# A change to a kernel

A Trainium2 kernel in raw Bass. Each change is traced through the code before it is run; then its result is given, and at the end why.

## The inputs

From the reference program:

~~~python
D_MODEL = 1024
BATCH = 1
SEQ = 1024
DEPTH = 1
SSM_WIDTH = D_MODEL // 2
SSM_GROUP = 16
SSM_GROUPS = SSM_WIDTH // SSM_GROUP
SSM_STATE = 64
SSM_CHUNK_MAX = 512
DT_MIN = 1e-3
DT_MAX = 1e-1
ATTN_HEADS = 8
HEAD_DIM = 64
ATTN_WIDTH = ATTN_HEADS * HEAD_DIM
IDX_HEADS = 8
IDX_DIM = 64
IDX_SCALE = (IDX_HEADS * IDX_DIM) ** -0.5
TOPK_MAX = 256
Q_BLOCK = 128
RMS_EPS = 1e-6
IN_WIDTHS = (
    SSM_WIDTH,
    SSM_WIDTH,
    ATTN_WIDTH,
    HEAD_DIM,
    HEAD_DIM,
    ATTN_WIDTH,
    IDX_HEADS * IDX_DIM,
    IDX_DIM,
    IDX_HEADS,
    D_MODEL,
    D_MODEL,
)
IN_COLS = sum(IN_WIDTHS)
IN_SPLITS = tuple(int(s) for s in np.cumsum(IN_WIDTHS)[:-1])
D_MIX = 2 * D_MODEL
D_ATT = D_MIX // 2
ATT_HEAD_DIM = 64
ATT_HEADS = D_ATT // ATT_HEAD_DIM
ATT_STEPS = 128
DILATIONS = (1, 4, 16)
D_SSM = D_MIX - D_ATT
SSM_HEAD_DIM = 64
SSM_HEADS = D_SSM // SSM_HEAD_DIM
SSM_GROUPS_2 = 2
SSM_STATE_2 = 128
CONV_WIDTH = 4
CHUNK = 128
NORM_EPS = 1e-5
def setup_inputs(seed=0):
    out = dict(first_inputs(seed))
    for name, value in second_inputs(seed + 1).items():
        if name != "x":
            out[name + "_2"] = value
    return out
def setup_inputs(seed=0):
    import zlib
    import numpy as np
    out = dict(_drawn_inputs(seed))
    spreads = {}
    factors = {'norm_g': 8.0,
     'b_mod': 8.0,
     'a_re': 64.0,
     'a_im': 64.0,
     'b_re': 64.0,
     'b_im': 64.0,
     'c_re': 64.0,
     'c_im': 64.0,
     'log_dt': 64.0,
     'b_glu': 50.274,
     'conv_b_2': 3.46,
     'ln_b_2': 2.676}
    for name, (base, spread) in spreads.items():
        noise = np.random.default_rng([zlib.crc32(name.encode()), seed]).standard_normal(out[name].shape)
        drawn = base * np.exp(spread * noise) if base else spread * noise
        out[name] = __import__('jax').numpy.asarray(drawn.astype(out[name].dtype))
    for name, factor in factors.items():
        out[name] = (out[name] * factor).astype(out[name].dtype)
    return out
~~~

## The kernel

This version passes the check below. Parts that the changes do not touch are left out, as marked.

~~~python
from contextlib import ExitStack
import numpy as np
import concourse.bass as bass
from concourse import mybir
F32 = mybir.dt.float32
BF16 = mybir.dt.bfloat16
ALU = mybir.AluOpType
ACT = mybir.ActivationFunctionType
AX_X = mybir.AxisListType.X
P = 128
SEQ = 1024
D = 1024
KD = D // P
NT = SEQ // P
# ... lines 15 to 24 left out
TOPK = 256
IDX_SCALE = 512.0 ** -0.5
# ... lines 27 to 34 left out
BIG = 1.0e30
# ... lines 36 to 41 left out
PI2_B = float(np.float32(0.0019350051879882812))
PI2_C = TWO_PI - PI2_A - PI2_B
SIN_SCALE = 6.2831845
HALF_PI = float(np.float32(np.pi / 2))
# ... lines 46 to 55 left out
CONSTS, NCONST = prefix([
    ("ident", 128), ("tri", 128), ("ones", 128), ("step", 256), ("ahead_fill", 128), ("ahead_big", 128)])
# ... lines 58 to 72 left out
    units[a:a + 16] = [(f"zs{m % 2}", m // 2) for m in range(16)]
    first["zs1"] = a + 1
    return units, first
UNITS, FIRST = unit_plan()
WHOLE = {"small", "qi", "q", "gate0", "gate1"}
SPLIT_LOADS = [n for n in LOADS if n not in WHOLE]
LOW, HIGH = 0, 1
PRODUCTS = ((LOW, HIGH), (HIGH, LOW), (HIGH, HIGH))
WIDE_BANKS = 4
PAIR0 = FIRST["pair0"]
# ... lines 83 to 89 stand in the diff
    return range(start, end)
def unit_bank(u):
    if UNITS[u][0] in ("gb1", "gate0"):
        return 0
    return u % 2 if FIRST["zs0"] <= u < PAIR_END else u % WIDE_BANKS
def bank_before(u):
    for v in range(u - 1, -1, -1):
        if unit_bank(v) == unit_bank(u):
            return v
    return None
def layer_kernel(nc, x, mods, loads, params, consts, rows, alibi, out, x2_dram, gates_dram, q_dram):
    ctx = ExitStack()
    with ctx:
        def sb(name, shape):
            return ctx.enter_context(nc.sbuf_tensor(name, shape, F32))
        def sem(name):
            return ctx.enter_context(nc.semaphore(name))
        W = sb("W", [P, 2, LOADW])
        hT = sb("hT", [P, KD, SEQ])
        arena = sb("arena", [P, 31744])
# ... lines 110 to 112 left out
        ps = ctx.enter_context(nc.psum_tensor("ps", [P, 8, BANK], F32))
        def area(a, n, pattern=None, **k):
            v = arena[:, a:a + n]
            return v.rearrange(pattern, **k) if pattern else v
# ... lines 117 to 121 left out
        def parts(v):
            b = v.bitcast(BF16)
            names = "abc"[:len(v.shape) - 2]
            lead = " ".join(names)
            return b.rearrange(f"p {lead} (n two) -> p {lead} n two", two=2)
        def low(v):
            b = parts(v)
            return b[:, :, LOW] if len(v.shape) == 2 else b[:, :, :, LOW]
        def high(v):
            b = parts(v)
            return b[:, :, HIGH] if len(v.shape) == 2 else b[:, :, :, HIGH]
        def little(n, pattern=None, **k):
            v = small[:, cursor[0]:cursor[0] + n]
# ... lines 135 to 143 stand in the diff
        qT1 = qiT
        gbT = area(0, 8192, "p (f t) -> p f t", f=KD)
        kiT = area(8704, 1024)
        ytile = area(8704, 1024)
        kiT_odd = area(26112, 1024)
        kT1 = area(9728, 1024)
        vw = area(10752, 1024, "p (t c) -> p t c", t=NT)
        U = area(11776, 4096, "p (g c) -> p g c", g=PAIRS)
# ... lines 152 to 157 stand in the diff
        relu_sl = [area(24064 + 1024 * s, 1024) for s in range(2)]
        tmp = [area(28160 + 512 * s, 512) for s in range(4)]
        XR = area(0, 8192, "p (t d) -> p t d", t=NT)
        gate = area(8704, 1024)
        frow = area(9728, 1024)
        bgate = area(24064, 1024)
        BH = area(15872, 1024, "p (r g s q) -> p r g s q", r=2, g=BATCH_PAIRS, s=SUB)
        CE = area(16896, 2048, "p (r g s q) -> p r g s q", r=2, g=BATCH_PAIRS, s=8)
        BT = area(18944, 1024, "p (r g m) -> p r g m", r=2, g=BATCH_PAIRS)
# ... lines 167 to 172 left out
        Z = area(0, 8192, "p (t d) -> p t d", t=NT)
        xs = area(8192, 8192, "p (t d) -> p t d", t=NT)
        mixS = area(8192, 8192, "p (f t) -> p f t", f=KD)
        BTf = area(16384, 2048, "p (g t) -> p g t", g=2)
        CTf = area(18432, 2048, "p (g t) -> p g t", g=2)
        Btok = area(20480, 2048, "p (t g n) -> p t g n", t=NT, g=2)
# ... lines 179 to 188 left out
        YA = area(0, 8192, "p (t d) -> p t d", t=NT)
        pq, pk_high, pk_low = ([area(at_ + 4096 * s, 1024).bitcast(BF16).rearrange("p (h t) -> p h t", h=2)
                                for s in range(2)] for at_ in (16384, 17408, 19456))
        pv_ = [area(18432 + 4096 * s, 1024, "p (t c) -> p t c", t=NT) for s in range(2)]
        mixA = area(16384, 8192, "p (f t) -> p f t", f=KD)
# ... lines 194 to 197 left out
        res = area(0, 8192, "p (t d) -> p t d", t=NT)
# ... lines 199 to 204 left out
        zt = little(1024)
        kT1_odd = zt
        ss = little(8)
        ss2 = little(8)
        ssp = little(64)
        rs = little(8)
        csil = little(8)
        sc1 = little(8)
        shf = little(8)
        gam = little(8)
        half_pi = little(1)
        dts, ard, aid, kk, th, r1, r2 = (little(16) for _ in range(7))
        pw = little(160, "p (r k g) -> p r k g", r=2, k=5)
        coef = little(32, "p (r g) -> p r g", r=2)
        frac = little(16)
        rho = little(16)
        mx = little(8)
        mneg4 = little(4)
        den = little(128)
        rden = little(16)
# ... lines 225 to 230 stand in the diff
        s_con = sem("constants_loaded")
        s_x = [sem(f"x_loaded{h}") for h in range(2)]
        s_modw = [sem(f"modulation_loaded{m}") for m in range(4)]
        s_macc = sem("modulation_summed")
        s_mcol = sem("modulation_turned")
        s_unit = sem("unit_multiplied")
        s_free = sem("unit_evacuated")
        s_v = sem("vector_step")
        s_a = sem("scalar_step")
# ... lines 240 to 246 stand in the diff
        s_high = sem("pair_high_parts")
        s_zero = sem("key_halves_zeroed")
        s_h2 = sem("second_hT_high")
        s_mixh = {n: sem(f"{n}_mix_high") for n in ("ssm", "att")}
        s_csil = sem("silu_c_ready")
        s_ssq = sem("squares_summed")
        s_mean = sem("mean_square_ready")
        s_root = sem("root_ready")
        s_xn = sem("tile_normalised")
        s_xt = sem("tile_transposed")
        s_mod = sem("scale_shift_ready")
        s_htv = sem("hT_written_by_vector")
        s_hta = sem("hT_written_by_scalar")
# ... lines 260 to 262 left out
        s_mask = sem("masks_ready")
# ... lines 264 to 283 left out
        s_spill = [sem(f"gate_stored{i}") for i in range(3)]
# ... lines 285 to 305 left out
        s_nrm = {n: [sem(f"{n}_{w}") for w in ("squares", "mean", "root", "scaled", "transposed", "placed")]
# ... lines 307 to 311 left out
        s_att = [{w: sem(f"att{b}_{w}") for w in ("scores", "biased", "exp", "transposed", "copied", "weighted",
                                                  "read", "yT", "yT_used")} for b in (1, 2)]
        block = ctx.enter_context(nc.Block())
        def unit_end(name):
            return max(u for u, (load, _) in enumerate(UNITS) if load == name) + 1
# ... lines 317 to 321 left out
        def sc_at(i):
            return SC[:, 64 * i * (i + 1):64 * i * (i + 1) + P * (i + 1)]
        def turned(n):
            return n % KD, n // KD
        def mod_weights(m):
            return W[:, m, :] if m < 2 else hT[:, 4 * m - 8:4 * m - 4, :].rearrange("p k t -> p (k t)")
        items1 = [(i, h, i, h) for i in range(NT) for h in range(HEADS1)]
        items2 = [(h, i, i, h) for h in range(HEADS2) for i in range(NT)]
# ... lines 330 to 340 left out
        def _(sp):
            def load(n):
                if n >= 2:
                    sp.wait_ge(s_unit, unit_end(LOADS[n - 2]))
# ... lines 345 to 348 left out
            nc.sync.dma_start(XR0[:, 0:4, :], x[0:512].rearrange("(t p) d -> p t d", p=P)).then_inc(s_x[0], 16)
            nc.sync.dma_start(ck[:], consts).then_inc(s_con, 16)
            nc.sync.dma_start(mod_weights(0), mods[0]).then_inc(s_modw[0], 16)
            nc.sync.dma_start(XR0[:, 4:8, :], x[512:1024].rearrange("(t p) d -> p t d", p=P)).then_inc(s_x[1], 16)
# ... lines 353 to 356 left out
            for n in range(1, len(LOADS)):
# ... lines 358 to 364 left out
                if name == "zb":
                    for slot in range(2):
                        sp.wait_ge(s_qst[slot], 16 * 4)
                    nc.sync.dma_start(qT1.rearrange("p f t -> p (f t)"), q_dram).then_inc(s_qback, 16)
                if name in SPILLED:
                    for u in range(FIRST[name], unit_end(name)):
                        slot, _ = spill_slot(u)
                        at_ = (4 * int(name[2]) + UNITS[u][1] // 2) * SEQ + (UNITS[u][1] % 2) * 512
                        sp.wait_ge(s_free, u + 1)
                        nc.sync.dma_start(gates_dram[int(name[1] == "b"), :, at_:at_ + 512], stage[slot])\
                            .then_inc(s_spill[slot], 16)
        @block.gpsimd
        def _(pool):
            chain = [0]
            def link(ins):
                chain[0] += 1
                ins.then_inc(s_g, 1)
                pool.wait_ge(s_g, chain[0])
            def mult(o, a, b):
                return nc.gpsimd.tensor_tensor(o, a, b, ALU.mult)
            def split(name):
                n = LOADS.index(name)
                pool.wait_ge(s_w[n % 2], 16 * (n // 2 + 1))
                w = W[:, n % 2, :]
                for a in range(0, LOADW, 512):
                    v = w[:, a:a + 512]
                    last = nc.gpsimd.tensor_tensor(low(v), v, high(v), ALU.subtract)
                last.then_inc(s_pack, 1)
                pool.wait_ge(s_pack, SPLIT_LOADS.index(name) + 1)
            nc.gpsimd.memset(kT1[64:128, :], 0.0).then_inc(s_zero, 1)
            nc.gpsimd.memset(kiT[64:128, :], 0.0).then_inc(s_zero, 1)
# ... lines 396 to 403 stand in the diff
                t1, t2 = (area(31368 + 64 * n, 64, "p (g q) -> p g q", g=BATCH_PAIRS) for n in range(2))
                cr = par("cr").rearrange("p (g q) -> p g q", g=PAIRS)[:, gs, :]
                ci = par("ci").rearrange("p (g q) -> p g q", g=PAIRS)[:, gs, :]
                if b:
                    pool.wait_ge(s_yps, b)
                for k in range(5):
                    er = pw[:, 0, k, gs].unsqueeze(2).to_broadcast([P, BATCH_PAIRS, PG])
                    ei = pw[:, 1, k, gs].unsqueeze(2).to_broadcast([P, BATCH_PAIRS, PG])
                    mult(t1, cr, er)
                    link(mult(t2, ci, ei))
                    for half in range(2):
                        rows_, cols = slice(64 * half, 64 * half + 64), slice(PG * half, PG * half + PG)
                        last = nc.gpsimd.tensor_tensor(CE[rows_, 0, :, 3 + k, cols], t1[rows_], t2[rows_], ALU.subtract)
# ... lines 417 to 420 left out
                    for half in range(2):
                        rows_, cols = slice(64 * half, 64 * half + 64), slice(PG * half, PG * half + PG)
                        last = nc.gpsimd.tensor_tensor(CE[rows_, 1, :, 3 + k, cols], t1[rows_], t2[rows_], ALU.subtract)
# ... lines 424 to 428 left out
            def turns(b):
# ... lines 430 to 432 left out
                link(mult(turn, con("step").unsqueeze(1).to_broadcast([P, BATCH_PAIRS, NCH]),
                          frac[:, gs].unsqueeze(2).to_broadcast([P, BATCH_PAIRS, NCH])))
                link(nc.gpsimd.tensor_scalar(sinT, cosT, ROUND, None, ALU.add))
                link(nc.gpsimd.tensor_scalar(sinT, sinT, ROUND, None, ALU.subtract))
                nc.gpsimd.tensor_tensor(sinT, cosT, sinT, ALU.subtract).then_inc(s_turn, 1)
                pool.wait_ge(s_turn, b + 1)
            def gelu_low(b):
                pool.wait_ge(s_ya, b + 1)
                v = yaT[:, b, :]
                nc.gpsimd.tensor_tensor(low(v), v, high(v), ALU.subtract).then_inc(s_yalow, 1)
# ... lines 443 to 454 stand in the diff
            for b, name in ((1, "ga1"), (2, "gb0"), (3, "glu")):
                turns(b)
                output_blocks(b)
                split(name)
                gelu_low(b - 1)
            gelu_low(3)
            split("zb")
            for slot in range(2):
                pool.wait_ge(s_spill[slot], 16 * 8)
            nc.gpsimd.dma_start(mT.rearrange("p f t -> p (f t)"), gates_dram[0]).then_inc(s_back[0], 16)
            for c in range(8):
# ... lines 466 to 471 left out
                nc.gpsimd.tensor_tensor(low(za), za, high(za), ALU.subtract).then_inc(s_comb, 1)
# ... lines 473 to 485 left out
            for slot, times in enumerate((12, 12, 8)):
                pool.wait_ge(s_spill[slot], 16 * times)
            nc.gpsimd.dma_start(gbT.rearrange("p f t -> p (f t)"), gates_dram[1]).then_inc(s_back[1], 16)
            pool.wait_ge(s_att[0]["yT_used"], NT)
# ... lines 490 to 513 left out
            for t in range(NT):
# ... lines 515 to 518 left out
            for m in range(16):
# ... lines 520 to 522 left out
                mult(d, d, cbm[m % 2].unsqueeze(1).to_broadcast([P, 8, CHUNK])).then_inc(s_mt, 1)
# ... lines 524 to 527 left out
            for j in range(8):
                pool.wait_ge(s_free, FIRST[f"pair{j}"] + 8)
                z_ = YA[:, :, j * P:(j + 1) * P]
                t_ = zt.rearrange("p (t c) -> p t c", t=NT)
# ... lines 532 to 536 left out
            pool.wait_ge(s_x2st, 16 * NT)
# ... lines 538 to 542 left out
            for t in range(NT):
                pool.wait_ge(s_ln[5], t + 1)
                nc.gpsimd.dma_start(out[t * P:(t + 1) * P, :], res[:, t, :]).then_inc(s_out, 16)
            pool.wait_ge(s_out, 16 * NT)
        @block.tensor
        def _(pe):
            mm = nc.tensor.matmul
            def operands(name, i):
                whole = name in WHOLE
                w = W[:, LOADS.index(name) % 2, :]
                def weights(steps, k, c0, n):
# ... lines 554 to 561 stand in the diff
                    return KD, [(full, lambda k: csil[:, k:k + 1].to_broadcast([P, P]),
                                 lambda k: weights(KD, k, 0, 512))]
                if name == "small" and i >= 4:
                    return KD, [(slice(j * P, j * P + 72), lambda k, t=4 * (i - 4) + j: acts(hT, k, t * P, P),
                                 lambda k: weights(KD, k, 256, 72)) for j in range(4)]
                if name == "glu":
                    c0 = (i % 2) * 512 + (i // 4) * P
                    h0 = ((i // 2) % 2) * 512
                    return 4, [(full, lambda k: weights(4, k, c0, P), lambda k: acts(yaT, k, h0, 512))]
                if name in ("ao", "bo"):
                    src = zaT if name == "ao" else ybT
                    return 4, [(full, lambda k: weights(4, k, (i // 2) * P, P), lambda k: acts(src, k, half, 512))]
                if name in ("out0", "out1", "zs0", "zs1"):
                    src = mT if name[0] == "o" else hT
                    return KD, [(full, lambda k: acts(src, k, i * P, P), lambda k: weights(KD, k, 0, 512))]
                if name == "dt":
                    return KD, [(slice(t * 16, t * 16 + 16), lambda k, t=t: acts(hT, k, t * P, P),
                                 lambda k: weights(KD, k, 0, 16)) for t in range(NT)]
                if name[:4] == "pair" and i >= 4:
                    return KD, [(slice(j * 256, j * 256 + 256), lambda k, t=2 * (i - 4) + j: acts(hT, k, t * P, P),
                                 lambda k: weights(KD, k, 256, 256)) for j in range(2)]
# ... lines 583 to 586 left out
                return KD, [(full, lambda k: weights(KD, k, (i // 2) * P, P), lambda k: acts(hT, k, half, 512))]
            def unit(u, share=None):
                name, i = UNITS[u]
                n = LOADS.index(name)
                whole = name in WHOLE
                if i == 0 and share != 1:
                    if whole:
# ... lines 594 to 609 left out
                for (cols, lhs, rhs), span in spans:
# ... lines 611 to 613 left out
                    for k in span:
                        left, right = lhs(k), rhs(k)
                        o = ps[:, unit_bank(u), cols]
                        if whole:
# ... lines 618 to 622 left out
                if share != 0:
                    last.then_inc(s_unit, 1)
            def units(name):
                for u in range(FIRST[name], unit_end(name)):
# ... lines 627 to 640 left out
            def attention(sems, items, groups, q_of, k_of, v_of, tiles, filler=None, extra=None):
                pending = []
                def weigh(pend):
                    n, g, b0, nb = pend
                    outer, inner, i, _ = items[n]
# ... lines 646 to 653 left out
                for n in range(len(items) + 1):
                    if n < len(items):
# ... lines 656 to 660 left out
                        for a in range(0, keys, BANK):
                            e = min(a + BANK, keys)
                            for m, k in enumerate(keys_of_part):
# ... lines 664 to 685 left out
            def turn_input(n):
# ... lines 687 to 689 left out
                if n >= 6:
                    pe.wait_ge(s_hta if n % 2 else s_htv, (n - 6) // 2 + 1)
                for j in range(4):
                    last = nc.tensor.transpose(ps[:, 2 + n % 6, j * P:(j + 1) * P],
                                               XR0[:, 4 * half + j, k * P:(k + 1) * P], ident)
# ... lines 695 to 698 left out
            for m in range(4):
                pe.wait_ge(s_macc, m + 1)
                for ct in range(4):
                    last = mm(ps[:, 0, 4 * m + ct:4 * m + ct + 1], mod_sum[m][:, ct * P:(ct + 1) * P], ones[:, 0:1],
# ... lines 703 to 706 left out
            pe.wait_ge(s_htv, 8)
            pe.wait_ge(s_hta, 8)
# ... lines 709 to 711 left out
            pe.wait_ge(s_free, unit_end("qi"))
            n = 0
            for i in range(2, NT):
                for h in range(HEADS1):
                    if n >= 2:
                        pe.wait_ge(s_ixr, n - 1)
                    keys = P * (i + 1)
                    for a in range(0, keys, BANK):
                        e = min(a + BANK, keys)
                        last = mm(ps[:, 4 + 2 * (n % 2) + a // BANK, 0:e - a], qiT[:, h // 2, i * P:(i + 1) * P],
                                  (kiT_odd if h % 2 else kiT)[:, a:e], start=True, stop=True)
                    last.then_inc(s_ixs, 1)
                    if n < 40 and n % 5 in (1, 3):
# ... lines 725 to 731 stand in the diff
                for u in beside(b, 0):
                    unit(u)
                pe.wait_ge(s_bh, b + 1)
                pe.wait_ge(s_bhg, 2 * (b + 1))
                if b:
                    pe.wait_ge(s_ysm, b)
                for r in range(2):
                    for g in range(BATCH_PAIRS):
                        nc.tensor.transpose(ps[:, 4 + r, g * P:(g + 1) * P],
# ... lines 741 to 773 left out
            pe.wait_ge(s_free, unit_end("ao"))
# ... lines 775 to 798 left out
            pe.wait_ge(s_yblow, NT)
# ... lines 800 to 806 left out
            def turn_channels(ct):
# ... lines 808 to 811 left out
                for t in range(NT):
# ... lines 813 to 823 left out
            mm(ps[:, 7, 128:256], ones, adt, start=True, stop=True).then_inc(s_cum, 1)
            def decay_rows(m):
# ... lines 826 to 828 left out
                for h in range(8):
                    a = adt[:, c * 16 + g * 8 + h:c * 16 + g * 8 + h + 1].to_broadcast([P, P])
# ... lines 831 to 858 left out
            for u in range(FIRST["pair0"] + 2, unit_end("pair0")):
# ... lines 860 to 864 left out
            pe.wait_ge(s_free, unit_end("pair0"))
# ... lines 866 to 882 left out
        def _(act):
            A = nc.scalar.activation
            chain = [0]
            def link(ins):
                chain[0] += 1
                ins.then_inc(s_a, 1)
                act.wait_ge(s_a, chain[0])
            def evac(u):
                name, i = UNITS[u]
                act.wait_ge(s_unit, u + 1)
                bank = ps[:, unit_bank(u), :]
                half = slice((i % 2) * 512, (i % 2) * 512 + 512)
                if name == "small" and i < 4:
# ... lines 896 to 898 left out
                    A(even[0:64, half], bank[0:64], ACT.Copy)
                    last = A(odd[64:128, half], bank[64:128], ACT.Copy)
                elif name == "small":
                    last = A(vw[:, 4 * (i - 4):4 * (i - 3), 0:72],
                             bank.rearrange("p (t c) -> p t c", t=4)[:, :, 0:72], ACT.Copy)
                elif name == "qi":
                    last = A(qiT[:, i // 2, half], bank, ACT.Copy)
                elif name == "xa":
# ... lines 907 to 910 left out
                    for s in range(SUB):
                        for j in range(4):
                            last = A(U[32 * s:32 * s + 32, 4 * (i // 2) + j, :], tokens[32 * j:32 * j + 32, s, :], ACT.Copy)
# ... lines 914 to 917 left out
                elif name == "glu":
# ... lines 919 to 923 left out
                    last = A(tmp[w % 4], bank, ACT.Sigmoid if i % 2 else ACT.Identity, bias=b)
                elif name in SPILLED:
                    slot, times = spill_slot(u)
                    if times:
                        act.wait_ge(s_spill[slot], 16 * times)
                    last = A(stage[slot], bank, ACT.Sigmoid)
                elif name in ("ao", "bo", "out0", "out1"):
                    c = {"ao": 8, "bo": 24, "out0": 40, "out1": 48}[name] + i
                    act.wait_ge(s_comb, max(c - 3, 8))
                    last = A(tmp[i % 4], bank, ACT.Copy)
                elif name == "q":
                    if i >= 2:
                        act.wait_ge(s_qst[i % 2], 16 * (i // 2))
                    last = A(q_stage[i % 2], bank, ACT.Copy, scale=-ATTN_SCALE)
                elif name[:4] == "gate":
                    r = int(name[4])
                    last = A(gate[:, 512 * r:512 * r + 512], bank, ACT.Copy)
                elif name == "dt":
                    last = A(dtr, bank[:, 0:128], ACT.Copy)
                elif name[:3] == "xbc":
# ... lines 944 to 946 left out
                    last = A(raw[ct % 2][:, 3 + (i % 2) * 512:3 + (i % 2) * 512 + 512], bank, ACT.Copy)
                elif name in ("zs0", "zs1"):
                    last = A(Z[:, i, int(name[2]) * 512:int(name[2]) * 512 + 512], bank, ACT.Silu)
                elif name[:4] == "pair":
# ... lines 951 to 955 left out
                    if i < 4:
                        for h in range(2):
                            own, other = slice(64 * h, 64 * h + 64), slice(64 - 64 * h, 128 - 64 * h)
                            if i < 2:
                                last = A(pq[j % 2][own, h, half], bank[own], ACT.Copy, scale=-ATTN_SCALE)
                            else:
                                A(pk_high[j % 2][own, h, half], bank[own], ACT.Copy)
                                last = A(pk_high[j % 2][other, h, half], bank[own], ACT.Copy)
                        last.then_inc(s_high, 1)
                        return
                    else:
# ... lines 967 to 969 left out
                        A(pv_[j % 2][:, ts_, :], b2[:, :, 0:P], ACT.Copy)
                        A(zt.rearrange("p (t c) -> p t c", t=NT)[:, ts_, :], b2[:, :, P:2 * P], ACT.Tanh, scale=0.5)
                        last = A(YA[:, ts_, j * P:(j + 1) * P], b2[:, :, P:2 * P], ACT.Copy, scale=0.5)
                last.then_inc(s_free, 1)
            def evacs(name):
                for u in range(FIRST[name], unit_end(name)):
                    evac(u)
            def high_tiles(dst, gains, made, done):
                for n in range(16):
                    act.wait_ge(made, n + 1)
                    k, half = turned(n)
                    A(high(dst[:, k, half * 512:half * 512 + 512]), ps[:, 4 + n % 4, :], ACT.Copy,
                      scale=gains[:, k:k + 1]).then_inc(done, 1)
            def pair_squares(j):
# ... lines 984 to 986 left out
                for t in range(NT):
                    last = A(pair_squared[t], YA[:, t, j * P:(j + 1) * P], ACT.Square,
                             accum_out=ssp[:, t * 8 + j:t * 8 + j + 1])
                last.then_inc(s_nrm["att"][0], 1)
            def attention(sems, items, groups, tiles, extra=None):
                for n in range(len(items) + 1):
                    if n < len(items):
# ... lines 994 to 999 left out
                        A(t, t, ACT.Exp, bias=mneg4[:, n % 4:n % 4 + 1], scale=-1.0,
                          accum_out=den[:, (outer % 2) * 8 + inner:(outer % 2) * 8 + inner + 1]).then_inc(sems["exp"], 1)
# ... lines 1002 to 1005 left out
            for half in range(2):
                act.wait_ge(s_x[half], 16)
                if half:
                    act.wait_ge(s_ssq, 1)
                for t in range(4):
                    last = A(square_junk[t], XR0[:, 4 * half + t, :], ACT.Square,
                             accum_out=ss[:, 4 * half + t:4 * half + t + 1])
                last.then_inc(s_ssq, 1)
                act.wait_ge(s_mean, half + 1)
                A(rs[:, 4 * half:4 * half + 4], rs[:, 4 * half:4 * half + 4], ACT.Sqrt).then_inc(s_root, 1)
            A(dts, par("ldt"), ACT.Exp).then_inc(s_prm, 1)
            act.wait_ge(s_mod, 1)
# ... lines 1018 to 1025 stand in the diff
            A(r1, ard, ACT.Exp)
            A(rho, ard, ACT.Exp, scale=4.0).then_inc(s_prm, 1)
            A(th, th, ACT.Sin)
            A(r2, r2, ACT.Sin, scale=-1.0, bias=half_pi).then_inc(s_prm, 1)
            for n in range(6 * HEADS1):
                keys = P * (2 + n // HEADS1 + 1)
                act.wait_ge(s_ixs, n + 1)
                if n >= 2:
                    act.wait_ge(s_ixa, n - 1)
                b = 4 + 2 * (n % 2)
                A(relu_sl[n % 2][:, 0:keys], ps[:, b:b + 2, :].rearrange("p a b -> p (a b)")[:, 0:keys], ACT.Relu,
                  scale=IDX_SCALE).then_inc(s_ixr, 1)
# ... lines 1038 to 1040 left out
            for b in range(4):
                act.wait_ge(s_turn, b + 1)
                link(A(cosT, sinT, ACT.Abs))
                A(cosT, cosT, ACT.Sin, scale=-SIN_SCALE, bias=half_pi)
                A(sinT, sinT, ACT.Sin, scale=SIN_SCALE).then_inc(s_trig, 1)
# ... lines 1046 to 1050 left out
                for r in range(2):
                    A(BT[:, r].rearrange("p g m -> p (g m)"), ps[:, 4 + r, :], ACT.Copy)
                A(TP.rearrange("p g m -> p (g m)"), ps[:, 6, :], ACT.Copy).then_inc(s_ste, 1)
# ... lines 1054 to 1080 left out
            for t in range(NT + 1):
                if t < NT:
                    evac(FIRST["out1"] + t)
                if t >= 1:
                    act.wait_ge(s_comb, 48 + t)
                    A(hT[:, t - 1, :], XR[:, t - 1, :], ACT.Square, accum_out=ss[:, t - 1:t]).then_inc(s_x2n[0], 1)
                    act.wait_ge(s_x2n[1], t)
                    A(rs[:, t - 1:t], rs[:, t - 1:t], ACT.Sqrt).then_inc(s_x2n[2], 1)
            for n in range(16):
                act.wait_ge(s_xt2, n + 1)
                k, half = turned(n)
                A(high(hT[:, k, half * 512:half * 512 + 512]), ps[:, 4 + n % 4, :], ACT.Copy)\
# ... lines 1093 to 1095 left out
            link(A(dtv, dtv, ACT.Exp, scale=-1.0))
# ... lines 1097 to 1110 left out
            act.wait_ge(s_x2st, 16 * NT)
            act.wait_ge(s_cum, 1)
            A(cst, ps[:, 7, 0:128], ACT.Copy)
# ... lines 1114 to 1117 left out
            def gated_squares(m):
# ... lines 1119 to 1121 left out
                A(squared, Z[:, m // 2, (m % 2) * 512:(m % 2) * 512 + 512], ACT.Square,
                  accum_out=ssp[:, m:m + 1]).then_inc(s_nrm["ssm"][0], 1)
# ... lines 1124 to 1137 left out
            for u in range(FIRST["pair0"] + 2, unit_end("pair0")):
# ... lines 1139 to 1150 left out
            for t in range(NT):
                act.wait_ge(s_free, len(UNITS) - 3 + t // 2)
                A(hT[:, t, :], res[:, t, :], ACT.Copy, accum_out=ss[:, t:t + 1]).then_inc(s_ln[0], 1)
                act.wait_ge(s_ln[1], t + 1)
                A(hT[:, t, :], res[:, t, :], ACT.Square, bias=nmu[:, t:t + 1],
                  accum_out=ss2[:, t:t + 1]).then_inc(s_ln[2], 1)
# ... lines 1157 to 1159 left out
        def _(dve):
            chain = [0]
            V = nc.vector
            def link(ins):
                chain[0] += 1
                ins.then_inc(s_v, 1)
                dve.wait_ge(s_v, chain[0])
# ... lines 1167 to 1173 left out
            def low_parts(j, i):
# ... lines 1175 to 1178 left out
                for h in range(2):
                    own, other = slice(64 * h, 64 * h + 64), slice(64 - 64 * h, 128 - 64 * h)
                    if i < 2:
                        last = V.scalar_tensor_tensor(pq[j % 2][other, h, half], bank[own], -ATTN_SCALE,
                                                      pq[j % 2][own, h, half], ALU.mult, ALU.subtract)
                    else:
                        for to in (own, other):
                            last = V.tensor_tensor(pk_low[j % 2][to, h, half], bank[own],
                                                   pk_high[j % 2][own, h, half], ALU.subtract)
                last.then_inc(s_free, 1)
            def attention(sems, items, groups, tiles, bias_of, close, extra=None):
# ... lines 1190 to 1196 left out
                for n in range(len(items) + 3):
                    if n < len(items):
# ... lines 1199 to 1202 left out
                        V.tensor_tensor_reduce(tiles["sbuf"][n % 2][:, 0:keys],
                                               ps[:, 2:4, :].rearrange("p a b -> p (a b)")[:, 0:keys], bias_of(items[n]),
                                               1.0, BIG, ALU.add, ALU.min,
# ... lines 1206 to 1210 left out
                    if n >= 3 and items[n - 3][1] == 7:
# ... lines 1212 to 1215 left out
                        close(outer, ps[:, 6 + outer % 2, :].rearrange("p (a d) -> p a d", a=8),
                              r8.unsqueeze(2).to_broadcast([P, 8, DH]))
# ... lines 1218 to 1220 left out
            def modulation(m):
                dve.wait_ge(s_modw[m], 16)
                w = mod_weights(m).rearrange("p (k n) -> p k n", k=KD)
                link(V.tensor_scalar(mod_sum[m], w[:, 0, :], csil[:, 0:1], None, ALU.mult))
                for k in range(1, KD):
                    ins = V.scalar_tensor_tensor(mod_sum[m], w[:, k, :], csil[:, k:k + 1], mod_sum[m], ALU.mult, ALU.add)
                    if k < KD - 1:
# ... lines 1228 to 1230 left out
            def normalise(half):
# ... lines 1232 to 1236 left out
                for t in range(4 * half, 4 * half + 4):
                    V.tensor_scalar(XR0[:, t, :], XR0[:, t, :], rs[:, t:t + 1], None, ALU.mult).then_inc(s_xn, 1)
            modulation(0)
            normalise(0)
            modulation(1)
            normalise(1)
            modulation(2)
            modulation(3)
            dve.wait_ge(s_mcol, 1)
            V.tensor_tensor(shf, ps[:, 0, 0:8], par("bshift"), ALU.add)
            link(V.tensor_tensor(sc1, ps[:, 0, 8:16], par("bscale"), ALU.add))
            V.scalar_tensor_tensor(sc1, sc1, 1.0, par("normg"), ALU.add, ALU.mult).then_inc(s_mod, 1)
            dve.wait_ge(s_mod, 1)
# ... lines 1250 to 1256 stand in the diff
            link(mult(aid, par("ai"), dts))
            link(V.tensor_scalar(kk, aid, 1.0 / TWO_PI, None, ALU.mult))
            link(V.tensor_scalar(kk, kk, ROUND, None, ALU.add))
            link(V.tensor_scalar(kk, kk, ROUND, None, ALU.subtract))
            link(V.scalar_tensor_tensor(th, kk, -PI2_A, aid, ALU.mult, ALU.add))
            link(V.scalar_tensor_tensor(th, kk, -PI2_B, th, ALU.mult, ALU.add))
            link(V.scalar_tensor_tensor(th, kk, -PI2_C, th, ALU.mult, ALU.add))
            link(V.tensor_scalar(th, th, 3.1415925, -3.1415925, ALU.min, ALU.max))
            link(V.tensor_scalar(frac, th, SUB / TWO_PI, None, ALU.mult))
            link(V.tensor_scalar(kk, frac, ROUND, None, ALU.add))
            link(V.tensor_scalar(kk, kk, ROUND, None, ALU.subtract))
            V.tensor_tensor(frac, frac, kk, ALU.subtract)
# ... lines 1269 to 1275 left out
            for k, (a, b) in ((2, (1, 1)), (3, (2, 1)), (4, (2, 2))):
# ... lines 1277 to 1280 left out
                V.tensor_tensor(pw[:, 0, k, :], r1, r2, ALU.subtract)
# ... lines 1282 to 1286 left out
            link(V.tensor_scalar(kk, pw[:, 0, 1, :], 1.0, None, ALU.subtract))
# ... lines 1288 to 1292 left out
            link(V.tensor_tensor(th, th, aid, ALU.subtract))
            mult(coef[:, 0, :], r1, dts)
            mult(coef[:, 1, :], th, dts).then_inc(s_prv, 1)
            dve.wait_ge(s_prv, 2)
            bb = area(30728, 512, "p (r g q) -> p r g q", r=2, g=PAIRS)
            t256 = area(28672, 512, "p (r g q) -> p r g q", r=2, g=PAIRS)
            br = par("br").rearrange("p (g q) -> p g q", g=PAIRS)
            bi = par("bi").rearrange("p (g q) -> p g q", g=PAIRS)
            co = [coef[:, r, :].unsqueeze(2).to_broadcast([P, PAIRS, PG]) for r in range(2)]
            mult(t256[:, 0], br, co[0])
            link(mult(t256[:, 1], bi, co[1]))
            link(V.tensor_tensor(bb[:, 0], t256[:, 0], t256[:, 1], ALU.subtract))
# ... lines 1305 to 1317 stand in the diff
                    link(V.match_replace(sc_at(i), mx, sc_at(i), TAKEN))
                    if r == TOPK // 8 - 1:
                        V.tensor_scalar(sc_at(i), sc_at(i), TAKEN_LIMIT, BIG, ALU.is_gt, ALU.mult).then_inc(s_mask, 1)
            chosen = 0
            n = 0
            for i in range(2, NT):
                for h in range(HEADS1):
                    keys = P * (i + 1)
                    dve.wait_ge(s_ixr, n + 1)
                    w = vw[:, i, 64 + h:65 + h]
                    if h == 0:
                        V.tensor_scalar(sc_at(i), relu_sl[n % 2][:, 0:keys], w, None, ALU.mult).then_inc(s_ixa, 1)
                    else:
                        dve.wait_ge(s_ixa, n)
                        V.scalar_tensor_tensor(sc_at(i), relu_sl[n % 2][:, 0:keys], w, sc_at(i), ALU.mult,
# ... lines 1333 to 1338 left out
                diag = sc_at(i)[:, P * i:P * (i + 1)]
                link(V.tensor_tensor(diag, diag, con("ahead_fill"), ALU.add))
            link(V.memset(SC[:, 0:3 * P], 0.0))
            V.tensor_copy(sc_at(0), con("ahead_big"))
            link(V.tensor_copy(sc_at(1)[:, P:2 * P], con("ahead_big")))
            for b in range(4):
# ... lines 1345 to 1348 left out
                for s in range(SUB):
                    k = 3 - s
                    er = pw[:, 0, k, gs].unsqueeze(2).to_broadcast([P, BATCH_PAIRS, PG])
                    ei = pw[:, 1, k, gs].unsqueeze(2).to_broadcast([P, BATCH_PAIRS, PG])
                    for r in range(2):
                        mult(t1, bb[:, r, gs], er)
                        link(mult(t2, bb[:, 1 - r, gs], ei))
                        for half in range(2):
                            rows_, cols = slice(64 * half, 64 * half + 64), slice(PG * half, PG * half + PG)
                            last = V.tensor_tensor(BH[rows_, r, :, s, cols], t1[rows_], t2[rows_],
                                                   ALU.add if r else ALU.subtract)
# ... lines 1360 to 1363 left out
                choose(chosen, chosen + CHOSEN[b][0])
                chosen += CHOSEN[b][0]
# ... lines 1366 to 1377 left out
                link(V.tensor_tensor(gi, by_pair(rot_a), by_pair(rot_b), ALU.subtract))
                for g in range(BATCH_PAIRS):
                    d0 = rho[:, BATCH_PAIRS * b + g:BATCH_PAIRS * b + g + 1].to_broadcast([P, NCH])
# ... lines 1381 to 1386 left out
                link(mult(gr, gr, by_pair(sinT)))
                link(V.tensor_tensor(gi, gi, gr, ALU.add))
                V.tensor_tensor(gr, by_pair(rot_a), by_pair(rot_b), ALU.subtract).then_inc(s_hout, 1)
                choose(chosen, chosen + CHOSEN[b][1])
                chosen += CHOSEN[b][1]
                dve.wait_ge(s_yps, b + 1)
                for g in range(BATCH_PAIRS):
                    q = BATCH_PAIRS * b + g
                    last = V.scalar_tensor_tensor(U[:, q, :], U[:, q, :], par("dskip")[:, q:q + 1],
# ... lines 1396 to 1401 stand in the diff
                if i >= 2:
                    dve.wait_ge(s_att[0]["yT"], i - 1)
                y = ytile[:, (i % 2) * 512:(i % 2) * 512 + 512]
                mult(y.rearrange("p (a d) -> p a d", a=8), o, r).then_inc(s_att[0]["read"], 1)
                if i >= 1:
                    gate_rows(i - 1)
            def gate_rows(i):
                dve.wait_ge(s_att[0]["yT"], i + 1)
                v = ybT[:, :, i * P:(i + 1) * P]
# ... lines 1411 to 1413 left out
                V.tensor_tensor(low(v), v, high(v), ALU.subtract).then_inc(s_yblow, 1)
            attention(s_att[0], items1, groups1, at1, lambda it: sc_at(it[2]), close1)
            gate_rows(7)
            def split_out(name):
# ... lines 1418 to 1421 left out
                V.tensor_tensor(low(w), w, high(w), ALU.subtract).then_inc(s_pack, 1)
            for i in range(16):
# ... lines 1424 to 1427 left out
                V.tensor_tensor(low(m), m, high(m), ALU.subtract).then_inc(s_mlow, 1)
            dve.wait_ge(s_free, unit_end("gate1"))
# ... lines 1430 to 1432 left out
            for t in range(NT):
# ... lines 1434 to 1442 left out
            for n in range(16):
                dve.wait_ge(s_h2, n + 1)
                k, half = turned(n)
                v = hT[:, k, half * 512:half * 512 + 512]
                V.tensor_tensor(low(v), ps[:, 4 + n % 4, :], high(v), ALU.subtract).then_inc(s_ht2, 1)
            for s in range(2):
                link(V.memset(raw[s][:, 0:3], 0.0))
            dve.wait_ge(s_free, unit_end("dt"))
            link(V.tensor_tensor(by_chunk(dtr), by_chunk(dtr), par("dtb").unsqueeze(1).to_broadcast([P, NT, 16]),
# ... lines 1452 to 1456 left out
            link(mult(by_chunk(adt), by_chunk(dtv), aexp.unsqueeze(1).to_broadcast([P, NT, 16])))
# ... lines 1458 to 1482 left out
            V.tensor_tensor(dte, ps[:, 7, 128:256], cst, ALU.subtract).then_inc(s_dtv, 1)
# ... lines 1484 to 1486 left out
            def per_head(v, m, w=DH):
                at_ = (m // 2) * 16 + (m % 2) * 8
                return v[:, at_:at_ + 8].unsqueeze(2).to_broadcast([P, 8, w])
            def decay_inputs(m):
# ... lines 1491 to 1495 left out
                link(V.tensor_tensor(d, ps[:, 2:4, :].rearrange("p a (h l) -> p (a h) l", h=4),
                                     per_head(cst, m, CHUNK), ALU.subtract))
# ... lines 1498 to 1503 left out
            for m in range(16):
# ... lines 1505 to 1509 left out
                link(mult(heads(yt2), heads(x_), par("dskip2")[:, g * 8:g * 8 + 8].unsqueeze(2).to_broadcast([P, 8, DH])))
# ... lines 1511 to 1521 left out
            def norm_rows(src, dst, gains, sems, high_done, count, parts_, between=()):
                dve.wait_ge(sems[0], count)
                link(V.tensor_reduce(ss, ssp[:, 0:NT * parts_].rearrange("p (t j) -> p t j", t=NT), AX_X, ALU.add))
                norm_scale((sems[0], count), sems[1], (sems[2], 1), NORM_EPS)
                for t in range(NT):
# ... lines 1527 to 1529 left out
                for n in range(16):
# ... lines 1531 to 1533 left out
                    V.scalar_tensor_tensor(low(v), ps[:, 4 + n % 4, :], gains[:, k:k + 1], high(v),
                                           ALU.mult, ALU.subtract).then_inc(sems[5], 1)
# ... lines 1536 to 1569 left out
            for u in range(FIRST["wo0"], len(UNITS)):
                name, i = UNITS[u]
                j = int(name[2])
                dve.wait_ge(s_unit, u + 1)
# ... lines 1574 to 1583 left out
def arrange(inputs):
# ... lines 1585 to 1648 left out
    for name, v in (("ident", np.eye(P)), ("tri", r[:, None] <= r[None, :]), ("ones", 1.0),
                    ("step", np.arange(NCH)[None, :]), ("ahead_fill", ahead * CAUSAL_FILL), ("ahead_big", ahead * BIG)):
# ... lines 1651 to 1653 left out
    alibi = np.stack([d, np.where(times > 0, -np.log(np.maximum(times, 1)), BIG)]).astype(np.float32)
    return {"x": a["x"][0], "mods": mods, "loads": loads, "params": params, "consts": consts, "rows": rows, "alibi": alibi}
def kernel(**inputs):
# ... lines 1657 to 1667 left out
    x2 = nc.dram_tensor("x2_scratch", (NT, P, D), _mybir.dt.float32, kind="Internal").ap()
    gates = nc.dram_tensor("gates_scratch", (2, P, KD * SEQ), _mybir.dt.float32, kind="Internal").ap()
# ... lines 1670 to 1673 left out
~~~

## The check

Each version is built for the chip and then run in the instruction-level simulator with its race detector on. The run must end, and the outputs must be finite and agree with the reference within bounds. A version can fail by a data race, a semaphore race, a deadlock, NaN or inf, wrong values, a read of memory that it has not written, or a refusal by the build. The simulator fills memory that was never written with NaN and refuses most reads of bytes that still belong to an earlier tile. The race detector takes semaphore waits and drains, with what follows from them, as order. Queue order serves between TensorE's matmuls and transposes, except in the row-tile case below; on another engine it does not order a compute instruction's write after an earlier compute instruction's read, whatever the distance. It also counts as data races, when nothing orders them, two engines on one PSUM bank and 32-partition quadrant, reads included; two matmuls from different row tiles of one tiling mode into one bank and quadrant; and two Pool instructions in which different Q7 cores both read or both write the same 16 partitions, the cores being counted from each operand's start partition. A wait on an engine's compute instruction covers its earlier compute instructions. Most reads of SBUF or PSUM bytes last written under another tensor's name are refused, padding included.

## Change 1, to the kernel above

~~~diff
--- before.py
+++ after.py
@@ -83,7 +83,8 @@
 PAIR_END = FIRST["wo0"]
 SPILLED = ("ga0", "ga1", "gb0", "gb1")
 BESIDE = ((1, 1, 3), (5, 1, 3), (5, 1, 3), (4, 0, 3))
-CHOSEN = ((40, 4), (14, 3), (11, 3), (9, 3))
+CHOSEN = ((36, 4), (10, 2), (8, 2), (2, 0))
+COUNTED = (5, 6, 7)
 def beside(b, place):
     start = FIRST["za"] + sum(sum(n) for n in BESIDE[:b]) + sum(BESIDE[b][:place])
     end = FIRST["glu"] if place == 3 else start + BESIDE[b][place]
@@ -135,9 +136,10 @@
             cursor[0] += n
             return v.rearrange(pattern, **k) if pattern else v
         ident, tri, ones = con("ident"), con("tri"), con("ones")
-        mod_sum = [area(19968 + 512 * m, 512) for m in range(4)]
-        square_junk = [area(22016 + 1024 * t, 1024) for t in range(4)]
-        XR0 = area(11776, 8192, "p (t d) -> p t d", t=NT)
+        mod_sum = [area(28672 + 512 * m, 512) for m in range(4)]
+        square_junk = [area(24064 + 512 * t, 512).bitcast(BF16) for t in range(4)]
+        XR0 = area(0, 8192, "p (t d) -> p t d", t=NT)
+        h_whole = [area(11776 + 1024 * k, 1024) for k in range(4)] + [area(19968 + 1024 * k, 1024) for k in range(4)]
         SC = area(0, 4608)
         qiT = area(4608, 4096, "p (f t) -> p f t", f=4)
         yaT = qiT
@@ -152,6 +154,8 @@
         mT = area(11776, 8192, "p (f t) -> p f t", f=KD)
         zaT = area(19968, 4096, "p (f t) -> p f t", f=4)
         ybT = zaT
+        flags = area(30208, 1024)
+        running = area(8704, 1024)
         q_stage = [area(27136 + 512 * s, 512) for s in range(2)]
         stage = [area(8704, 512), area(9216, 512), area(31232, 512)]
         zbT = area(24064, 4096, "p (f t) -> p f t", f=4)
@@ -225,6 +229,7 @@
         dtr, dtv, adt, cst, ecs, dte, ctot = (little(128) for _ in range(7))
         pair_squared = [dtr, dtv, adt, cst, ecs, dte, ctot, little(128)]
         aexp = little(16)
+        sign3, rank3, digits3, trial3, count3, hit3 = (little(4)[:, 0:3] for _ in range(6))
         nmu = little(8)
         s_w = [sem(f"weights_loaded{i}") for i in range(2)]
         s_par = sem("params_loaded")
@@ -240,7 +245,8 @@
         s_g = sem("gpsimd_step")
         s_pack = sem("load_split")
         s_x2n = [sem(f"second_input_{w}") for w in ("squares", "mean", "root")]
-        s_hlow = sem("first_hT_split")
+        s_hhigh = sem("first_hT_high")
+        s_hlow = sem("first_hT_low")
         s_yalow = sem("gelu_split")
         s_yblow = sem("gated_rows_split")
         s_mlow = sem("mixed_rows_split")
@@ -396,8 +402,6 @@
             nc.gpsimd.memset(kT1_odd[0:64, :], 0.0).then_inc(s_zero, 1)
             nc.gpsimd.memset(kiT_odd[0:64, :], 0.0).then_inc(s_zero, 1)
             pool.wait_ge(s_prv, 3)
-            pool.wait_ge(s_htv, 8)
-            pool.wait_ge(s_hta, 8)
             link(nc.gpsimd.memset(CE[:], 0.0))
             def output_blocks(b):
                 gs = slice(BATCH_PAIRS * b, BATCH_PAIRS * (b + 1))
@@ -443,12 +447,6 @@
                 pool.wait_ge(s_yalow, b + 1)
             split("xa")
             output_blocks(0)
-            pool.wait_ge(s_unit, unit_end("q"))
-            for k in range(2 * KD):
-                v = hT[:, k // 2, (k % 2) * 512:(k % 2) * 512 + 512]
-                last = nc.gpsimd.tensor_tensor(low(v), v, high(v), ALU.subtract)
-            last.then_inc(s_hlow, 1)
-            pool.wait_ge(s_hlow, 1)
             split("za")
             turns(0)
             split("ga0")
@@ -554,8 +552,7 @@
                     v = w.rearrange("p (k n) -> p k n", k=steps)[:, k, c0:c0 + n]
                     return v if whole else parts(v)
                 def acts(tile, k, t0, n):
-                    v = tile[:, k, t0:t0 + n]
-                    return v if whole else parts(v)
+                    return h_whole[k][:, t0:t0 + n] if whole else parts(tile[:, k, t0:t0 + n])
                 half = (i % 2) * 512
                 full = slice(0, 512)
                 if name[:4] == "gate":
@@ -725,7 +722,7 @@
                         unit(FIRST["q"] + n // 5, n % 5 // 2)
                     n += 1
             pe.wait_ge(s_ixr, n)
-            pe.wait_ge(s_hlow, 1)
+            pe.wait_ge(s_hlow, KD)
             units("xa")
             pe.wait_ge(s_free, unit_end("xa"))
             for b in range(4):
@@ -1018,8 +1015,12 @@
             for n in range(1, 16, 2):
                 k, half = turned(n)
                 act.wait_ge(s_xt, n + 1)
-                A(hT[:, k, half * 512:half * 512 + 512], ps[:, 2 + n % 6, :], ACT.Identity, scale=sc1[:, k:k + 1],
+                A(h_whole[k][:, half * 512:half * 512 + 512], ps[:, 2 + n % 6, :], ACT.Identity, scale=sc1[:, k:k + 1],
                   bias=shf[:, k:k + 1]).then_inc(s_hta, 1)
+            act.wait_ge(s_htv, 8)
+            act.wait_ge(s_hta, 8)
+            for k in range(KD):
+                A(high(hT[:, k, :]), h_whole[k], ACT.Copy).then_inc(s_hhigh, 1)
             evacs("small")
             evacs("qi")
             act.wait_ge(s_prv, 1)
@@ -1250,7 +1251,7 @@
             for n in range(0, 16, 2):
                 k, half = turned(n)
                 dve.wait_ge(s_xt, n + 1)
-                V.tensor_scalar(hT[:, k, half * 512:half * 512 + 512], ps[:, 2 + n % 6, :], sc1[:, k:k + 1],
+                V.tensor_scalar(h_whole[k][:, half * 512:half * 512 + 512], ps[:, 2 + n % 6, :], sc1[:, k:k + 1],
                                 shf[:, k:k + 1], ALU.mult, ALU.add).then_inc(s_htv, 1)
             dve.wait_ge(s_prm, 1)
             mult(ard, par("ar"), dts)
@@ -1305,13 +1306,15 @@
             mult(t256[:, 0], bi, co[0])
             link(mult(t256[:, 1], br, co[1]))
             link(V.tensor_tensor(bb[:, 1], t256[:, 0], t256[:, 1], ALU.add))
-            dve.wait_ge(s_hta, 8)
             link(V.memset(BH[:], 0.0))
             for r in range(2):
                 last = V.memset(Gs[r][:], 0.0)
             last.then_inc(s_prv, 1)
             dve.wait_ge(s_prv, 3)
-            choice = [(i, r) for i in range(2, NT) for r in range(TOPK // 8)]
+            for k in range(KD):
+                dve.wait_ge(s_hhigh, k + 1)
+                V.tensor_tensor(low(hT[:, k, :]), h_whole[k], high(hT[:, k, :]), ALU.subtract).then_inc(s_hlow, 1)
+            choice = [(i, r) for i in range(2, COUNTED[0]) for r in range(TOPK // 8)]
             def choose(start, end):
                 for i, r in choice[start:end]:
                     link(V.max(mx, sc_at(i)))
@@ -1396,6 +1399,44 @@
                                                   ps[:, 4 + g // 2, (g % 2) * NCH:(g % 2 + 1) * NCH], ALU.mult, ALU.add)
                 last.then_inc(s_ysm, 1)
             choose(chosen, len(choice))
+            I32 = mybir.dt.int32
+            junk = [flags.bitcast(BF16)[:, 0:768], flags.bitcast(BF16)[:, 768:1664], running.bitcast(BF16)[:, 0:1024]]
+            for slot in range(2):
+                dve.wait_ge(s_spill[slot], 16 * 12)
+            def count_at_least(b, level):
+                return V.tensor_scalar(junk[b], sc_at(COUNTED[b]), level, None, ALU.is_ge, ALU.add,
+                                       accum_out=count3[:, b:b + 1])
+            for b in range(3):
+                last = count_at_least(b, 0.0)
+            link(last)
+            link(V.tensor_scalar(hit3, count3, float(TOPK), None, ALU.is_ge))
+            V.tensor_scalar(sign3, hit3, 2.0, -1.0, ALU.mult, ALU.add)
+            for b, i in enumerate(COUNTED):
+                n = P * (i + 1)
+                last = V.tensor_scalar(rank3[:, b:b + 1], hit3[:, b:b + 1], float(2 * TOPK - 1 - n), float(n - TOPK + 1),
+                                       ALU.mult, ALU.add)
+            link(last)
+            for b, i in enumerate(COUNTED):
+                V.tensor_scalar(sc_at(i), sc_at(i), sign3[:, b:b + 1], None, ALU.mult)
+            link(V.memset(digits3, 0.0))
+            for bit in range(30, -1, -1):
+                link(V.tensor_scalar(trial3.bitcast(I32), digits3.bitcast(I32), 1 << bit, None, ALU.bitwise_or))
+                for b in range(3):
+                    last = count_at_least(b, trial3[:, b:b + 1])
+                link(last)
+                link(V.tensor_tensor(hit3, count3, rank3, ALU.is_ge))
+                link(V.copy_predicated(digits3, hit3.bitcast(I32), trial3))
+            for b, i in enumerate(COUNTED):
+                n = P * (i + 1)
+                s_, f_, c_ = sc_at(i), flags[:, 0:n], running[:, 0:n]
+                link(V.tensor_scalar(s_, s_, digits3[:, b:b + 1], sign3[:, b:b + 1], ALU.subtract, ALU.mult))
+                link(V.tensor_scalar(c_, s_, 0.0, None, ALU.is_gt, ALU.add, accum_out=count3[:, b:b + 1]))
+                V.tensor_scalar(rank3[:, b:b + 1], count3[:, b:b + 1], -1.0, float(TOPK), ALU.mult, ALU.add)
+                link(V.tensor_scalar(f_, s_, 0.0, None, ALU.is_equal))
+                link(V.tensor_tensor_scan(c_, ones[:, 0:1].to_broadcast([P, n]), f_, 0.0, ALU.mult, ALU.add))
+                link(V.scalar_tensor_tensor(f_, c_, rank3[:, b:b + 1], f_, ALU.is_le, ALU.mult))
+                link(V.scalar_tensor_tensor(s_, s_, 0.0, f_, ALU.is_gt, ALU.add))
+                V.tensor_scalar(s_, s_, 0.0, BIG, ALU.is_equal, ALU.mult).then_inc(s_mask, 1)
             dve.wait_ge(s_mask, 6)
             dve.wait_ge(s_comb, 24)
             def close1(i, o, r):
~~~

### Trace

1. Hunks in order.
- `CHOSEN` shrinks to 64 steps, and `COUNTED = (5, 6, 7)` is new.
- `mod_sum` moves to 28672..30720, `square_junk` to 24064..26112 as bf16, `XR0` to 0..8192. `h_whole` is new at 11776..15872 and 19968..24064.
- `flags` is 30208..31232, `running` 8704..9728.
- Six `little(4)` views and `s_hhigh` are new.
- Pool loses its `s_htv`/`s_hta` waits and the hT split.
- `acts` reads `h_whole` for whole loads. PE waits `s_hlow >= KD`.
- ACT and DVE write `h_whole`. ACT writes high parts of hT, DVE low parts. DVE drops `s_hta`.
- `choice` covers blocks 2..4. A bit search makes masks 5..7.

2. Does `XR0` at 0..8192 meet an early user? Pool memsets start at 8704, 9728 and 26112, plus `kT1_odd` in `small`. `SC` (0..4608) is first written by DVE after `s_ixr`, and `qiT` (4608..8704) by ACT after `s_unit` of "qi". PE issues those matmuls after all transposes, and its matmul-type work completes in program order. The reads of `XR0` precede both.

3. `square_junk[t]`: 512 words viewed as bf16 give 1024 elements, equal to one row of `XR0`. The second half waits `s_ssq` 1. Later `relu_sl` covers the same bytes; ACT passes `act.wait_ge(s_mean, half + 1)` first, which comes after the squares. `kiT_odd` begins at 26112, just past the end. `mod_sum` ends at 30720, before `bb` at 30728; `t256` at 28672 is written by DVE after `s_mcol`, so PE has read the sums.

4. What did the removed Pool waits guard? CE is 16896..18944, formerly under XR0. Neither half of `h_whole` touches 15872..19968, so BH, CE and BT are free early. Gs stands in left-out lines, so its address cannot be confirmed. 19968..24064 becomes `zaT` while the batches run, which makes that place unlikely for Gs.

5. `h_whole` writes: n=0 DVE k=0 half 0; n=1 ACT k=1; n=8 k=0 half 1; n=15 k=7 half 1. All 16 halves are filled. PE waits `s_htv` 8 and `s_hta` 8 before "small". ACT waits both again, then `A(high(hT[:, k, :]), h_whole[k], ACT.Copy)`. hT earlier held modulation weights 2 and 3; DVE's `s_htv` increments follow all its modulation reads, and its reads followed the DMA waits. DVE waits `s_hhigh` k+1 and writes the low part: other bytes of each word. With k=7 `s_hlow` is 8, PE's count.

6. Could "xa" overwrite `h_whole[0..3]` through U while someone reads? ACT writes U after `s_unit` for xa. PE reached xa after q's matmuls and after `pe.wait_ge(s_hlow, KD)`, which covers DVE's reads and, through `s_hhigh`, ACT's own reads. za comes later, so the upper half has the same cover. A cycle? ACT makes the high parts before `evacs("small")`, needing only DVE's 8 increments, which precede everything DVE waits for here. No cycle.

7. Whole loads: small, qi and q read `h_whole[k][:, t0:t0 + n]`; the gates use `csil`. Others read `parts(tile...)`. The offset for small reaches 7*128+128=1024. Shapes agree.

8. Choice count: 3*32=96. The batches take 40+12+10+2=64; the index loop takes 32. `s_mask` gets 3 there and 3 from the search, meeting `dve.wait_ge(s_mask, 6)`.

9. Does `dve.wait_ge(s_spill[slot], 16 * 12)` hang? Pool later waits totals (12, 12, 8), and 8 each after ga0 and ga1. So slots 0 and 1 serve ga0, ga1 and gb0 (24 units), and slot 2 at 31232 serves the eight gb1 units. gb0 ends before "glu" by `beside`, without the masks. The wait is reachable, and it orders `running` after the DMA reads of the stages. `flags` ends at 31232, beside slot 2, and starts at 30208, where `tmp` ends. `bb` inside it was last read by DVE in batch 3, followed by links. Attention tile addresses are left out, but DVE's final mask wait precedes their use.

10. Junk shapes: 768, 1664-768=896 and 1024 match blocks 5, 6, 7. The bf16 output holds only 0 and 1; the count accumulates into fp32. The three writes are disjoint, and `link(last)` covers all before the next bit. The ranges sc_at(5..7), 1920..2688, 2688..3584, 3584..4608, are disjoint.

11. Arithmetic. If count(s>=0) >= 256, sign is +1 and rank = (511-n)+(n-255)=256. Otherwise sign is -1 and rank n-255, the right rank in the negated row. First trial: bit 30 gives 2.0. The result after bit 0 is the largest pattern whose count reaches the rank. Inf or NaN patterns need a digit prefix of 0x7f000000, above the magnitude of `CAUSAL_FILL`, so they are not accepted. The Trainium skill says bit ops take raw bits and a raw 32-bit immediate. `hit3` 1.0 is a nonzero predicate. A threshold of exactly zero could bring subnormals, but rank 256 of at most 1024 rarely lands there.

12. Mask: (sign*s-digit)*sign equals s minus the true threshold. The strict count gives the room left, the scan numbers ties, and `is_le` keeps the first ones. Selected becomes 1, then `is_equal` 0 times BIG gives 0 selected, BIG otherwise, the form `choose` leaves. Each dependent step is linked; `rank3` is unlinked when written but the next link covers it. Two pointer scalars are both fp32, and all SBUF operands start at partition 0.

13. `small` grows by 24 words. Its declared width is left out, so whether it fits is open.

14. Weighing: no fault found in printed lines. The riskiest new access is U over `h_whole`, closed by `pe.wait_ge(s_hlow, KD)`; next is `running` over the stages, closed by the `s_spill` waits. What remains is the unseen width of `small`, the unseen scratch addresses, and builder acceptance of the bf16 output with an accumulator. The forecast is a pass.

Verdict before the run: it passes the check (chance of passing: 77 in 100).

### Result

The version passed the check. It also gave the right result on a Trainium2 chip.

## Why change 1 passed

A near version failed with a data race:

~~~text
RaceCondition: Single-core race (core 0)
WRITE(arena) without proper synchronization with prior op WRITE(arena) which is DVE instruction #600, but this WRITE is only synchronized with DVE instructions through #595.
Prior Instruction I-16589 : DVE TensorScalarPtr wait:S[gate_stored1]>=128 out=[dt.bfloat16@arena_set+60416:[[63488, 128], [1, 768]], dt.float32@small_set+2693:[[2816, 128], [1, 1]]] in=[dt.float32@arena_set+1920:[[31744, 128], [1, 768]], 0] op0=AluOpType.is_ge reverse0=False op1=AluOpType.add reverse1=False apply_transpose=False is_tensor_scalar_addr=False is_scalar_tensor_tensor=False is_tensor_tensor_scan=False negate_second_output=False 
[cut]
~~~

From that version to this one:

~~~diff
--- before.py
+++ after.py
@@ -1401,10 +1401,9 @@
             choose(chosen, len(choice))
             I32 = mybir.dt.int32
-            junk = flags.bitcast(BF16)
+            junk = [flags.bitcast(BF16)[:, 0:768], flags.bitcast(BF16)[:, 768:1664], running.bitcast(BF16)[:, 0:1024]]
             for slot in range(2):
-                dve.wait_ge(s_spill[slot], 16 * 8)
+                dve.wait_ge(s_spill[slot], 16 * 12)
             def count_at_least(b, level):
-                n = P * (COUNTED[b] + 1)
-                return V.tensor_scalar(junk[:, 0:n], sc_at(COUNTED[b]), level, None, ALU.is_ge, ALU.add,
+                return V.tensor_scalar(junk[b], sc_at(COUNTED[b]), level, None, ALU.is_ge, ALU.add,
                                        accum_out=count3[:, b:b + 1])
             for b in range(3):
~~~

The easiest place to break is the counting round. `count_at_least` runs three times with no wait between, and each call writes a full comparison row besides its count.

The near version sent all three rows to `junk[:, 0:n]` with `junk = flags.bitcast(BF16)`. The message's prior write is the first of these. It starts at bf16 offset 60416 = 2 × 30208, has 768 elements, reads from 1920 (block 5), and waits for 128 = 16 × 8. The second write is cut off; likely it is the next count, for block 6. The later write is synchronized only through #595, before #600.

Here the outputs are `[:, 0:768]` and `[:, 768:1664]` of `flags`, and `[:, 0:1024]` of `running`, all disjoint. `link(last)` orders them before the next round; by the check's stated rule, a wait on an engine's compute instruction covers its earlier compute instructions. The deciding rule comes from the check and the message: queue order on this engine does not order the two writes.

The third row takes 1024 bf16 elements, or 512 words, of `running`: 8704 to 9216, which is stage slot 0. The later writes of `running[:, 0:n]` (the strict count and the scan), present in both versions, reach slot 1 (9216 to 9728) as well. The raised wait `16 * 12` covers those slots' DMA stores, going by Pool's totals `(12, 12, 8)`. That this wait is needed was not run separately.

The trace in hindsight. The forecast was right. Step 10 decided it: disjoint rows, then `link(last)`. Step 9 has one false phrase, "`bb` inside it": `bb` spans 30728 to 31240, while `flags` ends at 31232, so 8 words lie outside; its conclusion about DVE's links is unaffected. The pass settles for the simulator step 13's width of `small`: the near message prints a row of 2816 with `count3` at 2693. It also settles that the build takes the bf16 output with an accumulator. Step 4 guessed at Gs and step 9 left the attention tiles to unseen lines; the run shows no conflict there. Step 11's "rarely lands there" remains a guess about data. The separate chip run gave the right result.

To carry over. When a reduction is used only for its accumulator, check that the discarded full-size outputs of neighbouring unlinked instructions are disjoint, and that any borrowed buffer's DMA reads have been waited for.
